# A change to a kernel

A Trainium2 kernel in raw Bass. Each change is traced through the code before it is run; then its result is given, and at the end why.

## The inputs

From the reference program:

~~~python
D_MODEL = 1024
BATCH = 1
SEQ = 256
DEPTH = 1
GRID_W = 64
CTX_LEN = 256
D_MIX = D_MODEL
D_POOL = D_MIX // 2
POOL_WINDOWS = (2, 4, 8, 16)
POOL_GW = D_POOL // len(POOL_WINDOWS)
D_ATTN = D_MIX - D_POOL
NA_HEADS = 8
NA_HEAD_DIM = D_ATTN // NA_HEADS
NA_KH_MAX = 8
NA_KW = 16
D_IN = D_POOL + 3 * D_ATTN
PEER_HEADS = 8
PEER_NKEYS = 128
PEER_N_EXPERTS = PEER_NKEYS * PEER_NKEYS
PEER_TOPK = 16
PEER_DKEY = 256
PEER_TOKEN_BLOCK = 128
N_MOD = 6
EPS = 1e-6
HG_HEADS = 8
HG_DK = 128
HG_DV = 128
HG_WIDTH = HG_HEADS * HG_DK
HG_VWIDTH = HG_HEADS * HG_DV
HG_CHUNK = 64
NSA_HEADS = 16
NSA_KV = 4
NSA_GROUP = NSA_HEADS // NSA_KV
NSA_DH = 64
NSA_WIDTH = NSA_HEADS * NSA_DH
NSA_KVW = NSA_KV * NSA_DH
CMP_LEN = 32
CMP_STRIDE = 16
CMP_HIDDEN = 256
SEL_BLOCK = 64
SEL_TOPK = 16
WINDOW = 512
Q_BLOCK = 64
ROPE_THETA = 500000.0
ROPE_DIM = NSA_DH // 4
D_FF = 4 * D_MODEL
PLE_DIM = 256
NEG = -1e30
N_IN = int(sum(IN_SIZES))
_drawn_inputs = setup_inputs
def setup_inputs(seed=0):
    out = dict(first_inputs(seed))
    for name, value in second_inputs(seed + 1).items():
        if name != "x":
            out[name + "_2"] = value
    return out
def setup_inputs(seed=0):
    import zlib
    import numpy as np
    out = dict(_drawn_inputs(seed))
    spreads = {}
    factors = {'ada_b': 3.403, 'norm1_g': 3.552, 'na_rpb': 8.0, 'cmp_pe_k_2': 8.0, 'norm2_g': 3.219}
    for name, (base, spread) in spreads.items():
        noise = np.random.default_rng([zlib.crc32(name.encode()), seed]).standard_normal(out[name].shape)
        drawn = base * np.exp(spread * noise) if base else spread * noise
        out[name] = jnp.asarray(drawn.astype(out[name].dtype))
    for name, factor in factors.items():
        out[name] = (out[name] * factor).astype(out[name].dtype)
    return out
~~~

## The kernel

This version passes the check below. Parts that the changes do not touch are left out, as marked.

~~~python
from contextlib import ExitStack
import math
import numpy as np
import concourse.bass as bass
from concourse import mybir
P = 128
T = 256
TT = T // P
D = 1024
C = D // P
RING = 4
UNIT = 2048
GRID = 64
KW = 16
NA_H = 8
DH = 64
HP = 16
TOPK = 16
# ... lines 19 to 41 left out
CMP = (T - 32) // 16 + 1
HG_H = 8
NSA_H = 16
NSA_G = 4
EPS = 1e-6
NEG = -1e30
# ... lines 48 to 52 left out
ALU = mybir.AluOpType
# ... lines 54 to 68 stand in the diff
        if _t == 1 and _name in LATE_GATE:
            UNITS["late_gate", LATE_GATE[_name]] = _n
            _n += 1
        UNITS[_name, _t] = _n
# ... lines 73 to 76 left out
ADA_ROW = 8
# ... lines 78 to 86 left out
for _name, _count in (("ada_b", 48), ("norm1_g", 8), ("norm2_g", 8), ("c", 8), ("c_ctx", 8),
                      ("pool_scale", 4), ("pre_mix", 8), ("pre_mlp", 8), ("lb_logits", 16)):
# ... lines 89 to 94 left out
for _name, _count in (("causal", P), ("cmp_add", 2 * CMP), ("cmp_keep", 2 * CMP), ("rope_cos", T),
                      ("rope_sin", T), ("rope_swap", P), ("level_pack", LEVELS * 32),
                      ("scan_keep", P), ("post_mix", 8), ("post_mlp", 8)):
# ... lines 98 to 102 left out
    first = np.zeros((P, 2 * P + GRID + 32), np.float32)
# ... lines 104 to 112 left out
        at, n = CONST2[name]
# ... lines 114 to 134 left out
        half = 1 << level
# ... lines 136 to 142 left out
        lo, hi = np.clip(t - w // 2, 0, T), np.clip(t + w // 2, 0, T)
# ... lines 144 to 147 left out
def build(nc, weights, ada_weights, x, ctx_in, cols_in, rows_in, gnorm_in, const1, const2, rpb, pool_w, keys_in, experts,
          gate_w, pe_t, w2_in, p_t, out):
    with ExitStack() as stack:
        def sb(name, shape, dt=F32):
            return stack.enter_context(nc.sbuf_tensor(name, shape, dt))
        def sem(name):
            return stack.enter_context(nc.semaphore(name))
# ... lines 155 to 165 left out
        ident = c1[:, 0:P]
# ... lines 167 to 174 left out
            def take(self, *shape):
                n = math.prod(shape)
                ap = arena[:, self.at:self.at + n]
                self.at += n
                assert self.at <= ARENA, self.at
                if len(shape) == 2:
                    return ap.rearrange("p (a b) -> p a b", a=shape[0])
                if len(shape) == 3:
                    return ap.rearrange("p (a b c) -> p a b c", a=shape[0], b=shape[1])
                return ap
        a1 = Area(0)
        hat = a1.take(TT, D)
# ... lines 187 to 194 left out
        a1.at = 13200
# ... lines 196 to 209 left out
        ada_row = bias0.rearrange("p h c -> p (h c)")[:, 0:ADA_ROW * 256]
# ... lines 211 to 248 left out
        diag = sb("diag", [P, 4, P])
# ... lines 250 to 256 left out
        pe_cols = a3.take(2, 16)
# ... lines 258 to 263 left out
        vsw = a3.take(2, 512)
        kcvc = a3.take(4, T)
        hi_first = a3.take(D)
        k_across = a3.take(HG_H, P)
        OWN = (a3.at, BUF_AT + 5 * UNIT)
        class Own:
            def __init__(self, t):
                a = Area(OWN[t])
# ... lines 272 to 291 stand in the diff
                self.o_nat = self.side = self.hat3 = flat(self.level_x[0])
# ... lines 293 to 302 left out
                self.k_rot = inner.take(4, P)
# ... lines 304 to 310 stand in the diff
                self.at_stat = a.take(3, 16)
                self.at_pt = (a if t == 0 else Area(OWN[0])).take(self.n_pt, 512)
                self.end = max(self.end, a.at)
        own_of = [Own(t) for t in range(TT)]
        assert own_of[0].end <= OWN[1] - D and own_of[1].end <= ARENA, (own_of[0].end, own_of[1].end)
        banks = stack.enter_context(nc.psum_tensor("bank", [P, 8 * 512], F32))
        psum = [banks[:, b * 512:b * 512 + 512] for b in range(8)]
        loaded = [sem(f"unit_loaded{s}") for s in range(RING)]
        passed = [sem(f"unit_passed{s}") for s in range(RING)]
# ... lines 320 to 325 stand in the diff
        x_loaded = sem("x_loaded")
# ... lines 327 to 343 left out
        hat_ready = sem("hat_ready")
# ... lines 345 to 367 left out
        level_ready = sem("level_ready")
# ... lines 369 to 371 left out
        ya_ready = sem("ya_ready")
        rot_ready = sem("rot_ready")
        cmp_copied = sem("cmp_copied")
        cmp_in_ready = sem("cmp_in_ready")
        cmp_arg = sem("cmp_arg")
# ... lines 377 to 379 left out
        at_neg = sem("at_neg")
# ... lines 381 to 386 stand in the diff
        JOB = {}
        bank_of, turn_of = [], []
        ring_at = {}
        LOW, HIGH = (0, 1, 2, 3), (4, 5, 6, 7)
        def jobs(name, n, ring=LOW):
            JOB[name] = len(bank_of)
            for _ in range(n):
                b = ring[ring_at.get(ring, 0) % len(ring)]
                ring_at[ring] = ring_at.get(ring, 0) + 1
                turn_of.append(bank_of.count(b))
# ... lines 397 to 403 stand in the diff
        jobs("ada2", 1, (5,)), jobs("ada3", 1, (4,)), jobs("ada4", 1, (7,)), jobs("ada5", 1, (6,))
# ... lines 405 to 407 left out
        MOST = (0, 1, 2, 3, 4, 5)
        LAST = (6, 7)
        def attention_jobs(name, rounds, between=(), ring=MOST):
            for r in range(rounds + 1):
                if r < rounds:
                    for par in range(2):
                        jobs((name, "s", 2 * r + par), 1, ring)
                if r:
                    for par in range(2):
                        jobs((name, "t", 2 * r - 2 + par), 1, ring)
                if r in between:
                    jobs((name, "between", r), 1, ring)
# ... lines 420 to 439 left out
        def is_packed(t, n):
# ... lines 441 to 447 stand in the diff
            low, high = (LOW, HIGH) if t else ((2, 3, 4, 5), (6, 7))
# ... lines 449 to 454 left out
            for n in range(8):
# ... lines 456 to 468 stand in the diff
            jobs(("m_t", t), 2, low), jobs(("w_out2", t), 2, high), jobs(("ple", t), 2, high)
# ... lines 470 to 487 left out
        def bank(j):
            return psum[bank_of[j]]
        def is_filled(eng, j):
            eng.wait_ge(filled[bank_of[j]], turn_of[j] + 1)
        def is_emptied(eng, j):
            eng.wait_ge(emptied[bank_of[j]], turn_of[j] + 1)
# ... lines 494 to 519 left out
        def const(name):
            at, n = CONST2[name]
            return c2[:, at:at + n]
# ... lines 523 to 642 left out
        def _(pe):
            mm = nc.tensor.matmul
            def unit(u):
                pe.wait_ge(loaded[u % RING], 16 * (u // RING + 1))
                return ring[u % RING]
            def pass_previous(ins, u):
                if u:
                    ins.then_inc(passed[(u - 1) % RING], 1)
            def open_job(j):
                if turn_of[j]:
                    pe.wait_ge(emptied[bank_of[j]], turn_of[j])
                return bank(j)
# ... lines 655 to 721 left out
            def transposes(name, src):
                for k in range(4):
                    b = open_job(JOB[name] + k)
                    for m in range(2):
                        for t in range(TT):
                            at = m * T + t * P
                            last = nc.tensor.transpose(b[:, at:at + P], src[:, t, (2 * k + m) * P:(2 * k + m) * P + P],
                                                       ident)
                    last.then_inc(filled[bank_of[JOB[name] + k]], 1)
# ... lines 731 to 748 left out
            def turn_items(name, r, p, count):
                for k in (2 * r, 2 * r + 1):
# ... lines 751 to 753 left out
# ... lines 754 to 759 stand in the diff
            pe.wait_ge(c1_loaded, 16)
            for k in range(ADA_ROW):
# ... lines 762 to 770 stand in the diff
# ... lines 771 to 773 left out
            for k in range(2, 8):
                u, j = w_in_unit(k), JOB["w_in", k]
                if k == 4:
                    pe.wait_ge(hat_ready, 2)
# ... lines 778 to 1001 left out
            def token_unit(u, b, at, t):
                w = unit(u).rearrange("p (c n) -> p c n", c=C)
                for c in range(C):
                    last = mm(b[:, at:at + 256], act_t[:, c, t * P:t * P + P], w[:, c, :],
                              start=(c == 0), stop=(c == C - 1))
                    if c == 0:
                        pass_previous(last, u)
                return last
            def unit_pair(one, u, j, t):
                b = open_job(j)
                one(u, b, 0, t)
                one(u + 1, b, 256, t).then_inc(filled[bank_of[j]], 1)
# ... lines 1014 to 1027 left out
            def turn(name, t, src):
                for k in range(2):
                    j = JOB[name, t] + k
                    b = open_job(j)
                    for m in range(4):
                        last = nc.tensor.transpose(b[:, m * P:m * P + P], src[:, (4 * k + m) * P:(4 * k + m) * P + P],
                                                   ident)
                    last.then_inc(filled[bank_of[j]], 1)
            def all_emptied(j, n):
                for k in range(n):
                    is_emptied(pe, j + k)
# ... lines 1039 to 1074 left out
                    last.then_inc(filled[bank_of[j]], 1)
# ... lines 1076 to 1084 stand in the diff
                for k in range(4):
# ... lines 1086 to 1088 left out
                if t:
                    pe.wait_ge(res_ready, RES_AT["mlp", 0])
# ... lines 1091 to 1094 left out
                for n in range(8):
# ... lines 1096 to 1099 left out
                    if n < 7:
                        pe.wait_ge(level_ready, 8 * t + n + 1)
# ... lines 1102 to 1112 left out
                    for g in range(2):
                        j = JOB["level", t, n] + g
                        b = open_job(j)
                        for m in range(4):
                            h = 4 * g + m
                            for rows, columns in QUADRANTS[n]:
# ... lines 1119 to 1146 stand in the diff
                    b = open_job(j)
                    for m in range(4):
# ... lines 1149 to 1187 stand in the diff
                                  fold, start=True, stop=True)
# ... lines 1189 to 1204 left out
                for c in range(NSA_H // 2):
# ... lines 1206 to 1211 stand in the diff
                b = open_job(j)
# ... lines 1213 to 1238 left out
                def at_values(r):
# ... lines 1240 to 1245 left out
                    for c in cs:
                        s, g = JOB["at_sum", t] + c, c // 2
                        for branch in range(2):
                            for tile in range(t + 1):
                                m = branch * 2 + tile if t else 2 * (c % 2) + branch
                                for par in range(2):
                                    lo = par * DH
                                    last = mm(bank(s)[lo:lo + DH, 0:P],
                                              vsw[:, branch, tile * 256 + g * DH:tile * 256 + g * DH + DH],
# ... lines 1255 to 1266 stand in the diff
                    late_gate(1)
# ... lines 1268 to 1270 left out
                tile_rows("w_out2", 4, t, of_act)
# ... lines 1272 to 1276 left out
                pe.wait_ge(hat_ready, HAT_AT["v", t])
# ... lines 1278 to 1280 left out
                if t:
                    late_gate(3)
                    pe.wait_ge(res_ready, RES_AT["mlp", t])
# ... lines 1284 to 1291 left out
        def _(act):
# ... lines 1293 to 1306 left out
            def evacuate(j, dst, scale=1.0, func=ACT.Copy):
                is_filled(act, j)
                fn(dst, bank(j)[:, :], func, scale=scale).then_inc(emptied[bank_of[j]], 1)
# ... lines 1310 to 1481 left out
            def beat(t, n=1):
                if t:
                    return
                for _ in range(n):
                    for g in pairs_at(beats[0]):
                        pair_factors(g)
                    beats[0] += 1
# ... lines 1489 to 1503 left out
            def take_sums(name, t, dst, func=ACT.Copy):
                for half in range(2):
                    evacuate(JOB[name, t] + half, dst[:, half * 512:half * 512 + 512], func=func)
# ... lines 1507 to 1509 left out
            def take_late_gate(k):
# ... lines 1511 to 1516 stand in the diff
                    load_root()
# ... lines 1518 to 1541 left out
                for n in range(8):
# ... lines 1543 to 1548 left out
                    else:
                        fn(flat2(x), flat2(x), ACT.Exp).then_inc(level_exp, 1)
# ... lines 1551 to 1556 left out
                    if n - 1 in QUADRANTS:
                        for g in range(level_banks(t, n - 2)):
                            is_emptied(act, JOB["level", t, n - 2] + g)
                        for g in range(2):
# ... lines 1561 to 1563 left out
# ... lines 1564 to 1608 stand in the diff
                   [:, :, :, 0:own.n1 - own.n0], ACT.Gelu_apprx_tanh).then_inc(emptied[bank_of[j]], 1)
# ... lines 1610 to 1619 left out
                for r in range(4):
# ... lines 1621 to 1631 stand in the diff
                items, per = 2 * AT_ROUNDS[t], 2 if t else 4
                wide = 512 // per
# ... lines 1634 to 1643 left out
                def at_copy(n):
# ... lines 1645 to 1648 left out
                    fn(own.at_pt[:, n % own.n_pt, :], bank(j)[:, :], ACT.Copy).then_inc(emptied[bank_of[j]], 1)
                def at_sum(c):
                    j = JOB["at_sum", t] + c
                    is_filled(act, j)
                    fn(own.yb_t[:, c, :], bank(j)[:, 0:P], ACT.Copy).then_inc(emptied[bank_of[j]], 1)
                for r in range(AT_ROUNDS[t] + 1 + t):
# ... lines 1655 to 1658 left out
                    for n in (2 * r - 2, 2 * r - 1):
                        if 0 <= n < items:
# ... lines 1661 to 1669 stand in the diff
                        at_sum(2 * r - 2)
# ... lines 1671 to 1676 stand in the diff
# ... lines 1677 to 1746 left out
        def _(dve):
            v = nc.vector
            chain = [0]
            def link(ins):
                chain[0] += 1
                ins.then_inc(dve_chain, 1)
                dve.wait_ge(dve_chain, chain[0])
            def flat(ap):
                return ap.rearrange("p a b -> p (a b)")
            def add_bias(n):
                return v.tensor_tensor(mod[:, n], bank(JOB["ada01"])[:, 16 * n:16 * n + 16].rearrange("p (c z) -> p c z", z=2),
                                       cols[:, COLS["ada_b"][0] + 8 * n:COLS["ada_b"][0] + 8 * n + 8]
                                       .unsqueeze(2).broadcast_to([P, C, 2]), ALU.add)
# ... lines 1760 to 1812 left out
            def evacuate(j, dst):
                is_filled(dve, j)
                v.tensor_copy(dst, bank(j)[:, :]).then_inc(emptied[bank_of[j]], 1)
            def add_out(t):
# ... lines 1817 to 1825 left out
                v.tensor_tensor(res[:, t, :], res[:, t, :], scratch, ALU.add).then_inc(res_ready, 1)
            def out_hat(t):
                v.tensor_scalar(hat_of_tile[t], res[:, t, :], inverse_root(2, t), None, ALU.mult).then_inc(hat_ready, 1)
            def add_peer():
                for half in range(2):
# ... lines 1831 to 1833 left out
                    v.tensor_tensor(res[:, 0, at], res[:, 0, at], bank(j), ALU.add).then_inc(emptied[bank_of[j]], 1)
# ... lines 1835 to 1843 stand in the diff
# ... lines 1844 to 2035 left out
            def beat(t, n=1):
                if t:
                    return
                for _ in range(n):
                    for g in pairs_at(beats[0]):
                        pair_share(g)
                    beats[0] += 1
# ... lines 2043 to 2073 left out
            def times_branch(name, t, gate):
                for half in range(2):
                    j, at = JOB[name, t] + half, slice(half * 512, half * 512 + 512)
                    is_filled(dve, j)
                    v.tensor_tensor(gate[:, at], bank(j), gate[:, at], ALU.mult).then_inc(emptied[bank_of[j]], 1)
# ... lines 2079 to 2123 left out
            def level_take(own, t, n):
# ... lines 2125 to 2129 left out
                v.copy_predicated(own.pack, mask.unsqueeze(1).broadcast_to([P, HG_H, 32]),
                                  bank(j)[:, 0:HG_H * 32].rearrange("p (h t) -> p h t", h=HG_H)).then_inc(emptied[bank_of[j]], 1)
# ... lines 2132 to 2134 left out
            def first_norms(t):
# ... lines 2136 to 2140 left out
                else:
# ... lines 2142 to 2145 left out
                    for half in range(2):
                        dve.sem_inc(emptied[bank_of[JOB["x_nat", 1] + half]], 1)
                    link(v.tensor_tensor(summed, summed, gate_row2, ALU.mult))
                    v.tensor_tensor(res[:, 1, :], res[:, 1, :], summed, ALU.add).then_inc(res_ready, 1)
                norm_gained(3, 0, t, res[:, t, :], res[:, t, :]).then_inc(res_ready, 1)
# ... lines 2151 to 2156 stand in the diff
# ... lines 2157 to 2186 left out
                for n in range(8):
# ... lines 2188 to 2192 left out
# ... lines 2193 to 2208 stand in the diff
                beat(t)
                dve.wait_ge(oroot, t + 1)
                link(v.reciprocal(ostat[:, 3, some], ostat[:, 2, some]))
                link(v.tensor_tensor(o3(own.o_nat), o3(own.o_nat), ostat[:, 3, some].unsqueeze(2).broadcast_to([P, 8, P]),
# ... lines 2213 to 2226 stand in the diff
                    dst, src = (own.q_rot[:, 4 * k:4 * k + 4, :], own.nq[:, 4 * k:4 * k + 4, :]) if k < 2 else \
# ... lines 2228 to 2235 left out
                for half in range(2):
                    for a in range(2):
                        last = v.tensor_copy(kb[half * DH:half * DH + DH, :, a, now], own.k_rot[a * DH:a * DH + DH, :, :])
# ... lines 2239 to 2257 stand in the diff
                link(v.tensor_tensor(st[3], st[2], own.gates[:, 0:NSA_H], ALU.mult))
# ... lines 2259 to 2269 stand in the diff
                heads_gate = own.gates[:, NSA_H:3 * NSA_H].rearrange("p (b g m r) -> p g r m b", b=2, g=NSA_G, m=2)
                def at_max(k):
# ... lines 2272 to 2276 left out
                    v.tensor_reduce(own.at_stat[:, k % 3, 0:per], b, AX.X, ALU.max, negate=True).then_inc(at_neg, 1)
# ... lines 2278 to 2293 left out
                for k in range(items):
                    beat(t, 2)
                    if k + 1 < items:
# ... lines 2297 to 2304 stand in the diff
                    is_emptied(dve, JOB["branch_b", t] + k)
                v.tensor_tensor(own.ga, own.ga, own.gb, ALU.add).then_inc(merged_ready, 1)
# ... lines 2307 to 2343 left out
def column_units(w):
    return [w[:, n:n + 256].reshape(C, P, 256).transpose(1, 0, 2).reshape(P, UNIT) for n in range(0, w.shape[1], 256)]
# ... lines 2346 to 2354 left out
def kernel(**inputs):
# ... lines 2356 to 2360 left out
    first, second, band = constants()
    for name in ("post_mix", "post_mlp"):
        at, n = CONST2[name]
        second[:, at:at + n] = as_column(a[f"norm_{name}_2"])
    ada, w2 = a["ada_w"][0], a["w_in_2"][0]
    at = {"hq": 0, "hf": 1024, "hi": 2048, "hg": 3072, "nq": 4096, "kc": 5120, "vc": 5376, "ks": 5632,
          "vs": 5888, "kw": 6144, "vw": 6400, "gate": 6656, "ga": 6704, "gb": 7728}
    part = lambda name, n: w2[:, at[name]:at[name] + n]
    def compress_units(w):
        w = w.reshape(2, 16, DH, 256).transpose(0, 2, 1, 3).reshape(P, 16 * 256)
        return [w[:, :UNIT], w[:, UNIT:]]
# ... lines 2372 to 2376 left out
    }
# ... lines 2378 to 2386 stand in the diff
        "ple": row_units_of(a["w_ple_2"][0]), "ple_gate": row_units_of(a["w_ple_gate_2"][0]),
# ... lines 2388 to 2430 left out
~~~

## The check

Each version is built for the chip and then run in the instruction-level simulator with its race detector on. The run must end, and the outputs must be finite and agree with the reference within bounds. A version can fail by a data race, a semaphore race, a deadlock, NaN or inf, wrong values, a read of memory that it has not written, or a refusal by the build. The simulator fills memory that was never written with NaN and refuses most reads of bytes that still belong to an earlier tile.

## Change 1, to the kernel above

~~~diff
--- before.py
+++ after.py
@@ -54,15 +54,15 @@
 ACT = mybir.ActivationFunctionType
 AX = mybir.AxisListType
 UNITS = {}
-LATE_GATE = {"gb": 0, "w_out2": 1, "mlp": 2, "ple_gate": 3}
+LATE_GATE = {"side": 0, "w_out2": 1, "mlp": 2, "ple_gate": 3}
 _n = 0
 for _name, _count in (("ada", 8), ("w_in", 8), ("band", 1), ("w_out", 4), ("wq", 8)):
     UNITS[_name] = _n
     _n += _count - (len(STAY) if _name == "wq" else 0)
 QUERY_UNIT = {k: UNITS["wq"] + k - sum(s < k for s in STAY) for k in range(8) if k not in STAY}
 for _t in range(TT):
-    for _name, _count in (("hq_hf", 8), ("hi_hg", 8), ("nsa", 8), ("vs_vw", 2), ("ga", 4), ("wk1", 2), ("wv1", 2),
-                          ("branch_a", 4), ("gb", 4), ("branch_b", 4), ("w_out2", 4),
+    for _name, _count in (("hq_hf", 8), ("hi_hg", 8), ("nsa", 8), ("wk1", 2), ("vs", 1), ("wv1", 2), ("vw", 1),
+                          ("branch_a", 4), ("side", 8), ("branch_b", 4), ("w_out2", 4),
                           ("ple", 1), ("mlp", 32), ("ple_gate", 4)):
         if _t == 0 and _name == "ple_gate":
             continue
@@ -272,20 +272,19 @@
                 self.hqf = a.take(16, P)
                 self.hq, self.hk = self.hqf[:, 0:8, :], self.hqf[:, 8:16, :]
                 self.ya_t, self.yb_t, self.q_rot = self.hq, self.hq, self.hk
-                self.hi = a.take(D) if t else hi_first
+                self.hi = hi_first
                 self.hg = a.take(D)
                 self.gb = self.hg
                 self.nq = a.take(8, P) if t else act_t[:, :, P:T]
                 self.ksw = a.take(4, P)
                 self.ga = a.take(D)
                 self.gates = a.take(48)
+                own_cmp = a.take(2, 16 * 32) if t else None
                 later = a.at
                 self.level_x = [a.take(HG_H, P), a.take(HG_H, P)]
                 self.cum = a.take(HG_H, P)
                 self.ad = a.take(HG_H, P)
                 self.pack = a.take(HG_H, 32)
-                if t:
-                    self.ax = a.take(HG_H, P)
                 self.end = a.at
                 flat = lambda ap: ap.rearrange("p a b -> p (a b)")
                 self.logf = self.level_x[0]
@@ -304,7 +303,7 @@
                 assert inner.at <= a.at
                 self.n0, self.n1 = (0, 7) if t == 0 else (7, CMP)
                 self.cols = NSA_G * (self.n1 - self.n0)
-                self.cmp_in = a.take(2, 16 * 32)
+                self.cmp_in = own_cmp if t else a.take(2, 16 * 32)
                 self.cmp_s = a.take(NSA_H * CMP)
                 self.cmp_pt = self.cmp_rows = a.take(512)
                 self.cmp_stat = a.take(4 * NSA_H)
@@ -320,6 +319,7 @@
         filled = [sem(f"bank_filled{b}") for b in range(8)]
         emptied = [sem(f"bank_emptied{b}") for b in range(8)]
         silu_zero = sem("silu_zero")
+        idle_ready = sem("idle_ready")
         ada_loaded = [sem(f"ada_loaded{s}") for s in range(ADA_RING)]
         cols_loaded = sem("cols_loaded")
         c1_loaded = sem("c1_loaded")
@@ -381,6 +381,7 @@
         at_norm = sem("at_norm")
         merged_ready = sem("merged_ready")
         gate_ready = sem("gate_ready")
+        side_ready = sem("side_ready")
         part_squares = sem("part_squares")
         rest_ready = sem("rest_ready")
         stored = sem("stored")
@@ -397,7 +398,7 @@
                 bank_of.append(b)
         def sums(name, n):
             jobs(name, n, HIGH)
-        sums("ada01", 1), jobs("ada_row", ADA_ROW), jobs("x_t", 4)
+        jobs("warm_up", 1, (5,)), sums("ada01", 1), jobs("ada_row", 6), jobs("ada_row_rest", 2, (6, 7)), jobs("x_t", 4)
         jobs(("w_in", 2), 1), jobs(("w_in", 3), 1), jobs("ctx_t", 4)
         for k in range(4, 8):
             jobs(("w_in", k), 2)
@@ -441,7 +442,7 @@
             return n not in QUADRANTS
         def level_banks(t, n):
             return 1 if is_packed(t, n) else 2
-        GB_AT = ((1, 2), (2, 5))
+        SIDE_AT = ((0, 1, 2, 3), (1, 2, 3, 4, 5, 6, 7, 8))
         AT_ROUNDS = (NSA_G, NSA_H // 2)
         AT_FROM = (0, 2 * NSA_G)
         for t in range(TT):
@@ -456,13 +457,14 @@
                 if n % 2 == 0:
                     jobs(("nsa", t, n // 2), 1, low)
                 jobs(("level", t, n), level_banks(t, n), low)
-            if t:
-                jobs("across", 2, low)
-            jobs(("vsw", t), 1, low), jobs(("gates", t), 1, low), jobs(("o", t), 2, low), jobs(("ga", t), 2, low)
-            jobs(("cmp_row", t), 2, low), jobs(("ya_t", t), 2, low), jobs(("rope", t), 3, low)
+            jobs(("cmp_row", t), 1, high), jobs(("vsw", t), 1, high)
+            jobs(("gates", t), 1, low), jobs(("o", t), 2, low)
+            if t == 0:
+                jobs("k_turned", 2, low), jobs("state", 2, low)
             jobs(("cmp_hid", t), 1, low), jobs(("cmp_out", t), 2, low), jobs(("cmp_s", t), 1, low)
+            jobs(("ya_t", t), 2, low), jobs(("rope", t), 3, low)
             jobs(("branch_a", t), 2, high), jobs(("cmp_t", t), 1, low)
-            attention_jobs(("at", t), AT_ROUNDS[t], (0,) * t + GB_AT[t], MOST if t else low)
+            attention_jobs(("at", t), AT_ROUNDS[t], (0,) * t + SIDE_AT[t], MOST if t else low)
             jobs(("at_sum", t), NSA_H // 2, LAST), jobs(("branch_b", t), 2, high)
             if t:
                 jobs(("late_gate", 1), 1, high)
@@ -754,6 +756,13 @@
                     for m in range(4):
                         last = nc.tensor.transpose(b[:, m * P:m * P + P], p(k)[:, m * P:m * P + P], ident)
                     last.then_inc(filled[bank_of[j]], 1)
+            idle = diag.rearrange("p k n -> p (k n)")
+            def keep_busy(n):
+                for _ in range(n):
+                    last = mm(bank(JOB["warm_up"]), diag[:, 0, :], idle, start=True, stop=True)
+                return last
+            pe.wait_ge(idle_ready, 1)
+            keep_busy(3)
             pe.wait_ge(silu_ready, 2)
             pe.wait_ge(ones_ready, 1)
             b = open_job(JOB["ada01"])
@@ -762,9 +771,14 @@
                 ada_row_job(k)
                 if k:
                     ada_row_turn(k - 1, b)
+                if k == 5:
+                    pe.wait_ge(hat_ready, 1)
+                    transposes("x_t", hat)
+                elif k < 4:
+                    last = keep_busy(1)
+                    if k == 3:
+                        last.then_inc(filled[bank_of[JOB["warm_up"]]], 1)
             ada_row_turn(ADA_ROW - 1, b).then_inc(filled[bank_of[JOB["ada01"]]], 1)
-            pe.wait_ge(hat_ready, 1)
-            transposes("x_t", hat)
             for k in range(4):
                 is_emptied(pe, JOB["x_t"] + k)
             for v in range(2, 6):
@@ -1076,9 +1090,43 @@
             def late_gate(k):
                 j = JOB["late_gate", k]
                 token_unit(UNITS["late_gate", k], open_job(j), 0, 0).then_inc(filled[bank_of[j]], 1)
+            def turn_first_keys():
+                for g in range(2):
+                    j = JOB["k_turned"] + g
+                    b = open_job(j)
+                    for m in range(4):
+                        last = nc.tensor.transpose(b[:, m * P:m * P + P], k_across[:, 4 * g + m, :], ident)
+                    last.then_inc(filled[bank_of[j]], 1)
+            def first_state():
+                keys_turned = own_of[0].hk
+                all_emptied(JOB["k_turned"], 2)
+                for g in range(2):
+                    j = JOB["state"] + g
+                    b = open_job(j)
+                    for m in range(4):
+                        h = 4 * g + m
+                        last = mm(b[:, m * P:m * P + P], keys_turned[:, h, :], hi_first[:, h * P:h * P + P], start=True, stop=True)
+                    last.then_inc(filled[bank_of[j]], 1)
             def second_block(t):
                 own, now = own_of[t], slice(t * P, t * P + P)
                 of_act = lambda i: act_t[:, i, now]
+                def compress_units(kv):
+                    name = ("wk1", "wv1")[kv]
+                    j = JOB["cmp_row", t]
+                    b = bank(j) if kv else open_job(j)
+                    pe.wait_ge(cmp_in_ready, 2 * t + kv + 1)
+                    for k in range(2):
+                        w = unit(UNITS[name, t] + k).rearrange("p (l n) -> p l n", l=8)
+                        for l in range(8):
+                            lo = 32 * (l % 4)
+                            last = mm(b[lo:lo + 32, kv * 256:kv * 256 + 256],
+                                      own.cmp_in[:, kv, (8 * k + l) * 32:(8 * k + l) * 32 + 32],
+                                      w[:, l, :], start=(k == 0 and l < 4), stop=(k == 1 and l >= 4),
+                                      skip_group_check=True)
+                            if l == 0:
+                                pass_previous(last, UNITS[name, t] + k)
+                    if kv:
+                        last.then_inc(filled[bank_of[j]], 1)
                 pe.wait_ge(hat_ready, HAT_AT["u", t])
                 turn("u_t", t, own.hat3)
                 all_emptied(JOB["u_t", t], 2)
@@ -1119,28 +1167,23 @@
                                 last = mm(b[rows, m * P + columns.start:m * P + columns.stop], x[:, h, rows],
                                           x[:, h, columns], start=True, stop=True)
                         last.then_inc(filled[bank_of[j]], 1)
-                if t:
-                    pe.wait_ge(level_ready, 16)
-                    for g in range(2):
-                        j = JOB["across"] + g
-                        b = open_job(j)
-                        for m in range(4):
-                            h = 4 * g + m
-                            last = mm(b[:, m * P:m * P + P], k_across[:, h, :], own.level_x[1][:, h, :],
-                                      start=True, stop=True)
-                        last.then_inc(filled[bank_of[j]], 1)
-                unit_pair(token_unit, UNITS["vs_vw", t], JOB["vsw", t], t)
+                jv = JOB["vsw", t]
+                compress_units(0)
+                bv = open_job(jv)
+                token_unit(UNITS["vs", t], bv, 0, t)
                 pe.wait_ge(const2_loaded, 6 * 16)
                 j = JOB["gates", t]
                 b = open_job(j)
                 for c in range(C):
                     last = mm(b[:, 0:48], act_t[:, c, now], gw[:, c, :], start=(c == 0), stop=(c == C - 1))
                 last.then_inc(filled[bank_of[j]], 1)
+                compress_units(1)
                 for n in range(8):
                     all_emptied(JOB["level", t, n], level_banks(t, n))
                 pe.wait_ge(pack_placed, t + 1)
                 if t:
-                    all_emptied(JOB["across"], 2)
+                    all_emptied(JOB["state"], 2)
+                pe.wait_ge(level_ready, 8 * t + 8)
                 all_emptied(JOB["hi_hg", t], 4)
                 for g in range(2):
                     j = JOB["o", t] + g
@@ -1149,39 +1192,21 @@
                         h = 4 * g + m
                         o = b[:, m * P:m * P + P]
                         if t:
-                            mm(o, own.ax[:, h, :], hi_first[:, h * P:h * P + P], start=True, stop=False)
+                            mm(o, own.level_x[1][:, h, :], k_across[:, h, :], start=True, stop=False)
                         last = mm(o, own.ad[:, h, :], own.hi[:, h * P:h * P + P], start=(t == 0), stop=True)
                     last.then_inc(filled[bank_of[j]], 1)
-                for k in range(2):
-                    unit_pair(token_unit, UNITS["ga", t] + 2 * k, JOB["ga", t] + k, t)
+                if t == 0:
+                    turn_first_keys()
+                token_unit(UNITS["vw", t], bv, 256, t).then_inc(filled[bank_of[jv]], 1)
+                if t == 0:
+                    first_state()
                 cols, few = own.cols, slice(own.n0, own.n1)
-                for kv in range(2):
-                    name = ("wk1", "wv1")[kv]
-                    j = JOB["cmp_row", t] + kv
-                    b = open_job(j)
-                    pe.wait_ge(cmp_in_ready, 2 * t + kv + 1)
-                    for k in range(2):
-                        w = unit(UNITS[name, t] + k).rearrange("p (l n) -> p l n", l=8)
-                        for l in range(8):
-                            lo = 32 * (l % 4)
-                            last = mm(b[lo:lo + 32, 0:256], own.cmp_in[:, kv, (8 * k + l) * 32:(8 * k + l) * 32 + 32],
-                                      w[:, l, :], start=(k == 0 and l < 4), stop=(k == 1 and l >= 4),
-                                      skip_group_check=True)
-                            if l == 0:
-                                pass_previous(last, UNITS[name, t] + k)
-                    last.then_inc(filled[bank_of[j]], 1)
-                pe.wait_ge(ya_ready, t + 1)
-                turn("ya_t", t, own.o_nat)
                 for k in range(4):
                     is_emptied(pe, JOB["nsa", t, k])
-                for k in range(3):
-                    j = JOB["rope", t] + k
-                    mm(open_job(j), const("rope_swap"), own.nq[:, 4 * k:4 * k + 4, :] if k < 2 else own.ksw,
-                       start=True, stop=True).then_inc(filled[bank_of[j]], 1)
+                is_emptied(pe, JOB["cmp_row", t])
                 j = JOB["cmp_hid", t]
                 b = open_job(j)
                 for kv in range(2):
-                    is_emptied(pe, JOB["cmp_row", t] + kv)
                     for m in range(2):
                         at = (2 * kv + m) * 32
                         last = mm(b[:, at:at + 32], own.cmp_rows[:, kv * 256 + m * P:kv * 256 + m * P + P],
@@ -1206,6 +1231,12 @@
                     last = mm(b[:, 2 * c * CMP:(2 * c + 2) * CMP], own.nq[:, c, :], kcmp_t[:, c // 2, :, :],
                               start=True, stop=True)
                 last.then_inc(filled[bank_of[j]], 1)
+                pe.wait_ge(ya_ready, t + 1)
+                turn("ya_t", t, own.o_nat)
+                for k in range(3):
+                    j = JOB["rope", t] + k
+                    mm(open_job(j), const("rope_swap"), own.nq[:, 4 * k:4 * k + 4, :] if k < 2 else own.ksw,
+                       start=True, stop=True).then_inc(filled[bank_of[j]], 1)
                 all_emptied(JOB["ya_t", t], 2)
                 tile_rows("branch_a", 4, t, lambda i: own.ya_t[:, i, :])
                 j = JOB["cmp_t", t]
@@ -1255,12 +1286,16 @@
                                               own.at_pt[:, (2 * r + par) % own.n_pt, m * P:m * P + P],
                                               start=False, stop=(branch == 1 and tile == t), skip_group_check=True)
                         last.then_inc(filled[bank_of[s]], 1)
-                def gb_pair(r):
+                def side_units(r):
                     if t and r == 0:
                         late_gate(0)
-                    if r in GB_AT[t]:
-                        unit_pair(token_unit, UNITS["gb", t] + 2 * GB_AT[t].index(r), JOB[name, "between", r], t)
-                attention(AT_ROUNDS[t], 1 + t, at_scores, at_transposes, at_values, gb_pair)
+                    if r in SIDE_AT[t]:
+                        j, i = JOB[name, "between", r], SIDE_AT[t].index(r)
+                        if t:
+                            token_unit(UNITS["side", t] + i, open_job(j), 0, t).then_inc(filled[bank_of[j]], 1)
+                        else:
+                            unit_pair(token_unit, UNITS["side", t] + 2 * i, j, t)
+                attention(AT_ROUNDS[t], 1 + t, at_scores, at_transposes, at_values, side_units)
                 all_emptied(JOB["at_sum", t], NSA_H // 2)
                 tile_rows("branch_b", 4, t, lambda i: own.yb_t[:, i, :])
                 if t:
@@ -1511,6 +1546,17 @@
                 j = JOB["late_gate", k]
                 is_filled(act, j)
                 fn(own_of[0].side[:, k * 256:k * 256 + 256], bank(j)[:, 0:256], ACT.Copy).then_inc(emptied[bank_of[j]], 1)
+            def copy_blocks(t):
+                own = own_of[t]
+                for first in range(t + 1):
+                    is_emptied(act, JOB["nsa", first, 2])
+                for kv in range(2):
+                    for a in range(2):
+                        for b in range(2):
+                            src = kcvc[a * DH:a * DH + DH, 2 * kv:2 * kv + 2, 16 * own.n0 + 16 * b:16 * own.n1 + 16 * b]
+                            dst = own.cmp_in[b * DH:b * DH + DH, kv].rearrange("p (l c a n) -> p a l c n", l=16, c=2, a=2)
+                            last = fn(dst[:, a, :, :, 0:own.n1 - own.n0], src.rearrange("p c (n l) -> p l c n", l=16), ACT.Copy)
+                    last.then_inc(cmp_copied, 1)
             def second_block(t):
                 own, now = own_of[t], slice(t * P, t * P + P)
                 if t == 0:
@@ -1564,45 +1610,34 @@
                             for rows, columns in QUADRANTS[n - 1]:
                                 last = fn(own.ad[rows, 4 * g:4 * g + 4, columns], heads[rows, :, columns], ACT.Copy)
                             last.then_inc(emptied[bank_of[j]], 1)
+                    if n == 7:
+                        copy_blocks(t)
                     beat(t, 2)
                 is_emptied(act, JOB["level", t, 7])
                 for z in range(4):
                     few = slice(32 * z, 32 * z + 32)
                     last = fn(own.ad[few, :, few], own.pack[few, :, :], ACT.Copy)
                 last.then_inc(pack_placed, 1)
-                j = JOB["vsw", t]
-                is_filled(act, j)
-                fn(vsw[:, :, t * 256:t * 256 + 256], bank(j).rearrange("p (b n) -> p b n", b=2), ACT.Copy)\
-                    .then_inc(emptied[bank_of[j]], 1)
                 j = JOB["gates", t]
                 is_filled(act, j)
                 fn(own.gates, bank(j)[:, 0:48], ACT.Sigmoid).then_inc(emptied[bank_of[j]], 1)
                 beat(t, 2)
                 take_sums("o", t, own.o_nat)
+                if t == 0:
+                    for g in range(2):
+                        evacuate(JOB["k_turned"] + g, flat2(own.hk[:, 4 * g:4 * g + 4, :]))
                 beat(t)
                 act.wait_ge(ovar, t + 1)
                 fn(ostat[:, 2, 8 * t:8 * t + 8], ostat[:, 1, 8 * t:8 * t + 8], ACT.Sqrt).then_inc(oroot, 1)
-                is_emptied(act, JOB["nsa", t, 2])
-                if t:
-                    is_emptied(act, JOB["nsa", 0, 2])
-                for kv in range(2):
-                    for a in range(2):
-                        for b in range(2):
-                            src = kcvc[a * DH:a * DH + DH, 2 * kv:2 * kv + 2, 16 * own.n0 + 16 * b:16 * own.n1 + 16 * b]
-                            dst = own.cmp_in[b * DH:b * DH + DH, kv].rearrange("p (l c a n) -> p a l c n", l=16, c=2, a=2)
-                            last = fn(dst[:, a, :, :, 0:own.n1 - own.n0], src.rearrange("p c (n l) -> p l c n", l=16), ACT.Copy)
-                    last.then_inc(cmp_copied, 1)
-                beat(t, 2)
-                for half in range(2):
-                    evacuate(JOB["ga", t] + half, own.ga[:, half * 512:half * 512 + 512], func=ACT.Sigmoid)
-                    beat(t, 1 + half)
-                for kv in range(2):
-                    j = JOB["cmp_row", t] + kv
-                    is_filled(act, j)
-                    fn(own.cmp_rows[:, kv * 256:kv * 256 + 256], bank(j)[:, 0:256], ACT.Copy).then_inc(emptied[bank_of[j]], 1)
-                    beat(t)
-                j = JOB["ya_t", t]
-                evacuate(j, flat2(own.ya_t[:, 0:4, :]))
+                evacuate(JOB["cmp_row", t], own.cmp_rows)
+                j = JOB["vsw", t]
+                is_filled(act, j)
+                fn(vsw[:, :, t * 256:t * 256 + 256], bank(j).rearrange("p (b n) -> p b n", b=2), ACT.Copy)\
+                    .then_inc(emptied[bank_of[j]], 1)
+                if t == 0:
+                    for g in range(2):
+                        evacuate(JOB["state"] + g, flat2(k_across[:, 4 * g:4 * g + 4, :]))
+                beat(t)
                 j = JOB["cmp_hid", t]
                 is_filled(act, j)
                 fn(cmp_h[:, :, :, own.n0:own.n1], bank(j)[:, 0:4 * 32].rearrange("p (k g n) -> p k g n", k=4, g=NSA_G)
@@ -1621,11 +1656,12 @@
                     last = fn(vb5[32 * r:32 * r + own.n1, :, r // 2, (r % 2) * DH:(r % 2) * DH + DH],
                               bank(j + 1)[0:own.n1, 0:NSA_G * DH].rearrange("p (g d) -> p g d", g=NSA_G), ACT.Copy)
                 last.then_inc(emptied[bank_of[j + 1]], 1)
-                beat(t)
+                beat(t, 3)
+                evacuate(JOB["ya_t", t], flat2(own.ya_t[:, 0:4, :]))
                 act.wait_ge(cmp_arg, t + 1)
                 fn(own.cmp_s, own.cmp_s, ACT.Exp).then_inc(cmp_exp, 1)
-                beat(t)
-                beat(t, 2)
+                beat(t, 7)
+                take_sums("branch_a", t, own.ga)
                 evacuate(JOB["cmp_t", t], own.cmp_pt)
                 beat(t)
                 name = ("at", t)
@@ -1661,9 +1697,13 @@
                             at_copy(n)
                     if t and r == 0:
                         take_late_gate(0)
-                    if r in GB_AT[t]:
-                        i = GB_AT[t].index(r)
-                        evacuate(JOB[name, "between", r], own.gb[:, i * 512:i * 512 + 512], func=ACT.Sigmoid)
+                    if r in SIDE_AT[t]:
+                        i, j = SIDE_AT[t].index(r), JOB[name, "between", r]
+                        wide_gate = 256 if t else 512
+                        per_gate = D // wide_gate
+                        gate, at = own.gb if i >= per_gate else own.hi, i % per_gate * wide_gate
+                        is_filled(act, j)
+                        fn(gate[:, at:at + wide_gate], bank(j)[:, 0:wide_gate], ACT.Copy).then_inc(emptied[bank_of[j]], 1)
                     if t and r >= 2:
                         at_sum(r - 2)
                     if t == 0 and r >= 1:
@@ -1671,6 +1711,10 @@
                         at_sum(2 * r - 1)
                 beat(t, 4)
                 beat(t, 4)
+                for k in SIDE_AT[t]:
+                    is_emptied(act, JOB[name, "between", k])
+                fn(own.hi, own.hi, ACT.Sigmoid).then_inc(side_ready, 1)
+                fn(own.gb, own.gb, ACT.Sigmoid).then_inc(side_ready, 1)
                 if t:
                     take_late_gate(1)
                 take_turned("m_t", t)
@@ -1835,9 +1879,12 @@
                 for half in range(2):
                     is_emptied(dve, JOB["peer"] + half)
                 dve.sem_inc(res_ready, 1)
+            v.memset(diag[:, :, :], 0.0).then_inc(idle_ready, 1)
             dve.wait_ge(cols_loaded, 16)
             dve.wait_ge(silu_ready, 2)
             norm(0, res, hat)
+            is_filled(dve, JOB["warm_up"])
+            dve.sem_inc(emptied[bank_of[JOB["warm_up"]]], 1)
             s = JOB["ada01"]
             is_filled(dve, s)
             add_bias(0)
@@ -2151,6 +2198,12 @@
                 if t == 0:
                     early_dots(1)
                 hat_of(4, t, own_of[t].hat3)
+            def add_positions(t):
+                for kv in range(2):
+                    dve.wait_ge(cmp_copied, 2 * t + kv + 1)
+                    ci = own_of[t].cmp_in[:, kv, :].rearrange("p (l n) -> p l n", l=16)
+                    v.tensor_tensor(ci, ci, pe_cols[:, kv, :].unsqueeze(2).broadcast_to([P, 16, 32]), ALU.add)\
+                        .then_inc(cmp_in_ready, 1)
             def second_block(t):
                 own, now = own_of[t], slice(t * P, t * P + P)
                 if t == 0:
@@ -2193,16 +2246,14 @@
                     level_scale(own, t, n)
                     beat(t)
                 level_take(own, t, 7)
-                if t:
-                    for g in range(2):
-                        evacuate(JOB["across"] + g, flat(own.ax[:, 4 * g:4 * g + 4, :]))
+                if t == 0:
+                    link(v.memset(own.cmp_in.rearrange("p k (l g n) -> p (k l g) n", l=16, g=NSA_G)[:, :, 7:8], 0.0))
+                add_positions(t)
                 beat(t, 3)
                 for k in range(2):
                     is_emptied(dve, JOB["o", t] + k)
                 some = slice(8 * t, 8 * t + 8)
                 o3 = lambda ap: ap.rearrange("p (a b) -> p a b", b=P)
-                if t == 0:
-                    link(v.memset(own.cmp_in.rearrange("p k (l g n) -> p (k l g) n", l=16, g=NSA_G)[:, :, 7:8], 0.0))
                 link(v.tensor_tensor(own.o_sq, own.o_nat, own.o_nat, ALU.mult))
                 link(v.tensor_reduce(ostat[:, 0, some], o3(own.o_sq), AX.X, ALU.add))
                 v.tensor_scalar(ostat[:, 1, some], ostat[:, 0, some], 1.0 / P, EPS, ALU.mult, ALU.add).then_inc(ovar, 1)
@@ -2213,14 +2264,25 @@
                                      ALU.mult))
                 link(v.tensor_tensor(o3(own.o_nat), o3(own.o_nat), gnorm.unsqueeze(1).broadcast_to([P, 8, P]), ALU.mult))
                 v.tensor_tensor(own.o_nat, own.o_nat, own.hg, ALU.mult).then_inc(ya_ready, 1)
-                for kv in range(2):
-                    dve.wait_ge(cmp_copied, 2 * t + kv + 1)
-                    ci = own.cmp_in[:, kv, :].rearrange("p (l n) -> p l n", l=16)
-                    v.tensor_tensor(ci, ci, pe_cols[:, kv, :].unsqueeze(2).broadcast_to([P, 16, 32]), ALU.add)\
-                        .then_inc(cmp_in_ready, 1)
-                beat(t, 4)
+                beat(t, 2)
+                wide = [P, NSA_H, CMP]
+                j = JOB["cmp_s", t]
+                s3 = own.cmp_s.rearrange("p (h n) -> p h n", h=NSA_H)
+                add = const("cmp_add")[:, t * CMP:t * CMP + CMP].unsqueeze(1).broadcast_to(wide)
+                keep = const("cmp_keep")[:, t * CMP:t * CMP + CMP].unsqueeze(1).broadcast_to(wide)
+                st = [own.cmp_stat[:, k * NSA_H:k * NSA_H + NSA_H] for k in range(4)]
+                is_filled(dve, j)
+                v.tensor_tensor(s3, bank(j)[:, 0:NSA_H * CMP].rearrange("p (h n) -> p h n", h=NSA_H), add, ALU.add)\
+                    .then_inc(emptied[bank_of[j]], 1)
                 evacuate(JOB["ya_t", t] + 1, flat(own.ya_t[:, 4:8, :]))
+                is_emptied(dve, j)
+                link(v.tensor_reduce(st[0], s3, AX.X, ALU.max, negate=True))
+                v.tensor_tensor(s3, s3, st[0].unsqueeze(2).broadcast_to(wide), ALU.add).then_inc(cmp_arg, 1)
+                beat(t, 2)
                 four = [P, 4, P]
+                if t == 0:
+                    for g in range(2):
+                        is_emptied(dve, JOB["state"] + g)
                 cos, sin = (const(n)[:, now].unsqueeze(1).broadcast_to(four) for n in ("rope_cos", "rope_sin"))
                 for k in range(3):
                     j = JOB["rope", t] + k
@@ -2239,19 +2301,6 @@
                 last.then_inc(rot_ready, 1)
                 dve.wait_ge(vb_zero, 3)
                 is_emptied(dve, JOB["gates", t])
-                wide = [P, NSA_H, CMP]
-                j = JOB["cmp_s", t]
-                s3 = own.cmp_s.rearrange("p (h n) -> p h n", h=NSA_H)
-                add = const("cmp_add")[:, t * CMP:t * CMP + CMP].unsqueeze(1).broadcast_to(wide)
-                keep = const("cmp_keep")[:, t * CMP:t * CMP + CMP].unsqueeze(1).broadcast_to(wide)
-                st = [own.cmp_stat[:, k * NSA_H:k * NSA_H + NSA_H] for k in range(4)]
-                is_filled(dve, j)
-                v.tensor_tensor(s3, bank(j)[:, 0:NSA_H * CMP].rearrange("p (h n) -> p h n", h=NSA_H), add, ALU.add)\
-                    .then_inc(emptied[bank_of[j]], 1)
-                is_emptied(dve, j)
-                link(v.tensor_reduce(st[0], s3, AX.X, ALU.max, negate=True))
-                v.tensor_tensor(s3, s3, st[0].unsqueeze(2).broadcast_to(wide), ALU.add).then_inc(cmp_arg, 1)
-                beat(t)
                 dve.wait_ge(cmp_exp, t + 1)
                 link(v.tensor_reduce(st[1], s3, AX.X, ALU.add))
                 link(v.reciprocal(st[2], st[1]))
@@ -2259,11 +2308,7 @@
                 link(v.tensor_tensor(s3, s3, keep, ALU.mult))
                 v.tensor_tensor(cmp_p.rearrange("p (h n) -> p h n", h=NSA_H)[:, :, 0:CMP], s3,
                                 st[3].unsqueeze(2).broadcast_to(wide), ALU.mult).then_inc(cmp_ready, 1)
-                beat(t, 2)
-                for k in range(2):
-                    is_emptied(dve, JOB["ga", t] + k)
-                times_branch("branch_a", t, own.ga)
-                beat(t)
+                beat(t, 4)
                 name = ("at", t)
                 width = P * (t + 1)
                 items, per = 2 * AT_ROUNDS[t], 2 if t else 4
@@ -2297,8 +2342,11 @@
                         at_max(k + 1)
                     at_normalise(k)
                 beat(t, 4)
-                for k in GB_AT[t]:
-                    is_emptied(dve, JOB[name, "between", k])
+                for k in range(2):
+                    is_emptied(dve, JOB["branch_a", t] + k)
+                dve.wait_ge(side_ready, 2 * t + 1)
+                v.tensor_tensor(own.ga, own.ga, own.hi, ALU.mult)
+                dve.wait_ge(side_ready, 2 * t + 2)
                 beat(t, 4)
                 times_branch("branch_b", t, own.gb)
                 for k in range(2):
@@ -2378,9 +2426,9 @@
     block = {
         "hq_hf": column_units(part("hq", 2048)), "hi_hg": column_units(part("hi", 2048)),
         "nsa": column_units(part("nq", 1024)) + [column_units(part(n, 256))[0] for n in ("kc", "vc", "ks", "kw")],
-        "vs_vw": [column_units(part(n, 256))[0] for n in ("vs", "vw")],
-        "ga": column_units(part("ga", 1024)), "gb": column_units(part("gb", 1024)),
+        "vs": column_units(part("vs", 256)), "vw": column_units(part("vw", 256)),
         "wk1": compress_units(a["cmp_wk1_2"][0]), "wv1": compress_units(a["cmp_wv1_2"][0]),
+        "side": column_units(part("ga", 2048)),
         "branch_a": row_units_of(a["w_branch_a_2"][0]), "branch_b": row_units_of(a["w_branch_b_2"][0]),
         "w_out2": row_units_of(a["w_out_2"][0]),
         "mlp": staggered(column_units(a["w_up_2"][0]), row_units_of(a["w_down_2"][0])),
~~~

### Trace

1. The diff in order.
- `LATE_GATE` and the unit table: `vs_vw`, `ga` and `gb` become `vs`, `vw` and `side` (8), with wk1, vs, wv1, vw interleaved.
- `Own`: `hi` is `hi_first` for both tiles; t=1 gains `own_cmp` and loses `ax`.
- New semaphores `idle_ready`, `side_ready`.
- Jobs: `warm_up` on bank 5, `ada_row` split 6 + 2, `cmp_row` one bank, `k_turned` and `state` for t=0, `across` and `ga` gone, `SIDE_AT`.
- PE: idle matmuls, `x_t` moved into the ada loop, `compress_units`, first-tile state, cmp before ya/rope, side units.
- ACT: `copy_blocks` at n == 7, new evacuations, late sigmoids.
- DVE: diag memset, warm_up release, `add_positions` moved, cmp_s before rope, gate product late.
- Host: unit lists renamed.

2. Units. PE order per tile is wk1 (2), vs, wv1 (2), vw, branch_a (4), side (8). The table has the same order, and for t=1 `late_gate` 0 stands before side, as `late_gate(0)` at r=0 does. 2+1+2+1+4+8 = 18, equal to the old 2+4+2+2+4+4. Each consumer calls `pass_previous`. `part("ga", 2048)` spans 6704..8752, and gb starts at 7728 = 6704+1024, so columns fit.

3. Start-up banks. `warm_up` takes bank 5 turn 0, ada01 bank 4, ada_row 0,1,2,3,0,1, the rest 6,7. `JOB["ada_row"]+6` is the first rest job, since numbering is consecutive. x_t continues LOW at 6: banks 2,3,0,1. PE opens x_t at k==5, after jobs 4 and 5 on banks 0 and 1, so turns agree. Could x_t wait for something later on PE? It needs ada_row 2..5 emptied, not jobs 6 or 7. DVE does not reach ada01 until all turns are filled, and those turns already needed ada_row evacuated, so that evacuation is elsewhere.

4. Warm-up. DVE: `v.memset(diag[:, :, :], 0.0).then_inc(idle_ready, 1)`; PE waits 1 and runs 3+4 matmuls of 512 fp32 columns, one bank. The last at k=3 increments `filled[5]`. DVE waits for it after `norm`, then releases with `sem_inc`; ada2 on bank 5 has turn 1 and waits for emptied 1. PE's k==5 wait on `hat_ready` 1 is met by `norm`, which precedes DVE's warm_up wait. No cycle. The real writers of diag are left out.

5. Ring order in the second block, t=0, LOW (2,3,4,5): gates, o×2, k_turned×2, state×2, cmp_hid, cmp_out×2, cmp_s, ya_t×2, rope×3, cmp_t. PE opens in exactly that order. Four banks apart: state waits for o, cmp_hid for k_turned 0, cmp_out 1 for state 0, cmp_s for state 1, rope 2 for ya_t 0. ACT evacuates o, k_turned, cmp_row, vsw, state, cmp_hid, cmp_out, ya_t in this order. Of these jobs, ACT's `ovar` wait needs only o emptied. DVE takes cmp_s and then ya_t+1, which PE produces in that order. HIGH: cmp_row, vsw, branch_a; consistent for t=1 too.

6. PSUM groups. cmp_row now holds kv=0 in columns 0:256 and kv=1 in 256:512. The Trainium skill's PSUM page says a first matmul clears the bits over bank × quadrant. kv=0 is complete before kv=1 starts, so nothing still accumulates when the bits go. vs and vw likewise.

7. Arithmetic of the state. Old: `across` gave [key, query], then times hi. New: `k_across` transposed to [key, d], `keys_turned.T @ hi_first` gives [d, dv], and `own.level_x[1][:, h, :]` as lhsT gives query × dv. Same product. The added `level_ready` 8t+8 precedes both reads; t=1's first wait is 9, so t=0 does supply 8. The exact writer of k_across is not printed.

8. Reuse of hk. ACT writes it with k_turned; `q_rot` shares it. Can DVE's rope overwrite it under `first_state`? `is_emptied(dve, JOB["state"] + g)` closes that. State overwrites k_across only after state is filled, hence after the key transposes. t=1 waits on `all_emptied(JOB["state"], 2)`.

9. Reuse of hi. t=0 gates land in `own.hi` from r=0; PE's last reads (o, first_state) end before state is filled, which ACT awaited. t=1's o reads end before ACT takes o. DVE's `ga * hi` for t=0 comes before its in-order production of `hat_ready` for tile 1, which PE awaits before the new hi is produced. gb aliases hg, last read at `ya_ready`, which ACT passed through ya_t.

10. Gates. t=0: i=0,1 → hi, 2,3 → gb, 512 wide. t=1: i=0..3 → hi, 4..7 → gb, 256 wide. ACT waits for its own evacuations, then `side_ready` 2t+1, 2t+2, waited in order. `own.ga` is written by `v.tensor_tensor(own.ga, own.ga, own.hi, ALU.mult)` without an increment; does the final add read it stale? The `times_branch` instructions follow, and the waits for `branch_b` emptied stand before the add; the vector queue is strict FIFO, so the later completion covers it. branch_a's emptied wait orders ACT's write.

11. Attention with between each round. t=0, ring of four: s0 s1 b0 s2 s3 t0 t1 b1. t0 needs s1 emptied, t1 needs b0, b1 needs s2; ACT evacuates b0 in round 0 and b1 after copies in round 1. No wait on a later job. t=1 reaches r=8; ACT loops to 9 and the job list to 8.

12. Beats. ACT removed 2+3+2+1+1+2 = 11, now 1+3+7 = 11. DVE removed 4+1+2+1 = 8, now 2+2+4 = 8. Before `cmp_arg` ACT has made 4 and DVE needs 2, so neither starves the other on the printed lines.

13. cmp_in timing. ACT copies at n == 7 and DVE adds after `level_take(own, t, 7)`. ACT's nsa 2 wait: nsa 3 already reuses its bank, so it is emptied by then. DVE's memset touches column 7 and ACT columns 0:7, disjoint; `link` orders the add. Does t=0's cmp_in overlay cum, ad or pack, still live here? t=1 has `own_cmp` below `later`; t=0 takes it after hidden lines that set `a.at`. The old memset came before the o_sq write and survived it, so o_sq is clear of it; overlap with cum or ad cannot be settled from printed lines.

14. cmp_s earlier. It now precedes the ya_t evacuation. cmp_s lies after cmp_in, which old code wrote beside live o_nat, so o_nat is not hit. `is_emptied(dve, j)` closes the read-back, and `cmp_arg` the Exp.

15. Weighing: no printed line yields a failure. The riskiest access is the early t=0 cmp_in write during the levels, decided by unprinted allocation; separating t=1 alone suggests t=0 was already separate. The riskiest printed one, hk reuse, is closed by DVE's wait on `state`. The forecast is a pass.

Verdict before the run: it passes the check (chance of passing: 70 in 100).

### Result

The version deadlocked.

~~~text
DeadlockException: Deadlock detected!
simulate(): machine quiescent with 12 timeline(s) still parked — deadlock:
  Core 0: DVE waits for ACT, ACT waits for DVE.
  The program has branches, so an instruction said to be still to come may never run.
  Core 0: DVE is stuck at I-10262 (TensorTensor, kernel.py:2348): side_ready (Sem221) is 0 and must be >= 1. ACT I-7483 (Activation, kernel.py:1716) would add 1, but comes 9 instructions after I-7470, where ACT is stuck; 3 more instructions would add to it.
  Core 0: ACT is stuck at I-7470 (Activation, kernel.py:1511): dots_ready (Sem189) is 220 and must be >= 222. DVE I-10266 (TensorScalarPtr, kernel.py:2065) would add 1, but comes 2 instructions after I-10262, where DVE is stuck; 35 more instructions would add to it.
  Core 0: PL is stuck at I-1109 (Re
~~~

## Trying a fix

Two waits cross in tile 0. DVE stands at its product `own.ga` by `own.hi`, which waits for `side_ready` 1. ACT, inside a beat, waits for `dots_ready` 222 with 220 reached, and its first `side_ready` increment comes 9 instructions later. The next addition to `dots_ready` stands 2 instructions after the DVE product, so likely in the `beat(t, 4)` before `times_branch`. ACT is printed with two `beat(t, 4)` calls, 8 beats, ahead of the sigmoids; DVE has only 4 of its 8 ahead of its wait. Before the change DVE waited there for the `between` evacuations, which ACT made inside the rounds, ahead of those beats. The repair can signal `side_ready` before ACT needs the later dots. Moving both sigmoids directly behind the rounds restores that order and leaves every beat count alone.

~~~diff
--- before.py
+++ after.py
@@ -1710,10 +1710,10 @@
                         at_sum(2 * r - 2)
                         at_sum(2 * r - 1)
-                beat(t, 4)
-                beat(t, 4)
                 for k in SIDE_AT[t]:
                     is_emptied(act, JOB[name, "between", k])
                 fn(own.hi, own.hi, ACT.Sigmoid).then_inc(side_ready, 1)
                 fn(own.gb, own.gb, ACT.Sigmoid).then_inc(side_ready, 1)
+                beat(t, 4)
+                beat(t, 4)
                 if t:
                     take_late_gate(1)
~~~

The sigmoids need only ACT's own evacuations, all made in the rounds, so both `side_ready` increments now come without the last eight beats. DVE then reaches its own last four and supplies the dots. No count or space changes, and PE's last reads of `hi` are already over. What remains is a second fault that the deadlock hid: tile 1 with the shared `hi_first`, or the unlinked write of `own.ga`. A pass is more likely than not. Chance of passing: 77 in 100.

The patched version passed the check.

The run confirms that signalling `side_ready` before ACT's two `beat(t, 4)` calls cures the cycle and uncovers no second fault; the patched version was not run on a chip. No beat count changes. ACT gives up only running those eight beats ahead of the sigmoids. That the next dots lie in DVE's later `beat(t, 4)` rested on left-out lines, as "likely" said. Moving that DVE call ahead of the side waits is another place, untried.

## Why change 1 failed

The rule comes from the message and the code: an engine that stops at a wait runs none of its later increments, so two engines lock when the increment that each one needs stands behind the other's stopped wait. It is enough that one of the two increments comes ahead of its engine's wait: the patch moves `side_ready` ahead, and DVE's later dots still stand behind its wait. The Trainium skill calls unsatisfiable semaphore waits a cause of hangs, so a chip would hang too (not run).

The trace in hindsight. Step 12 went wrong: "Before `cmp_arg` ACT has made 4 and DVE needs 2, so neither starves the other on the printed lines." It compared added with removed beats, 11 with 11 and 8 with 8, which is right, but tested one wait only. Step 10 visited the new waits and said "ACT waits for its own evacuations, then `side_ready`", omitting the two `beat(t, 4)` printed just before. ACT's `pair_factors` and DVE's `pair_share` both run over `pairs_at(beats[0])`, which should have raised the question. Step 15's "no printed line yields a failure" was wrong for the same reason: the beats and the `side_ready` waits of the cycle are printed, though the `dots_ready` lines are not.

Step 13's bank-reuse remark concerns only whether the nsa wait is met; the wait itself, `is_emptied(act, JOB["nsa", first, 2])`, gives the ordering. Step 10's argument for `own.ga` stands: the Trainium skill says a same-engine read-after-write is not safe by order alone, and the step rests on the intervening operations with their semaphore waits. The patched version keeps those lines.

To carry over. When a change adds a wait between two engines that also trade paired interleaved work, count that work before the increment on one engine and before the wait on the other. Equal totals over the whole block do not show that the order is safe.
